# A change to a kernel

A Trainium2 kernel in Tile. Each change is traced through the code before it is run; then its result is given, and at the end why.

## The inputs

From the reference program:

~~~python
D_MODEL = 1024
BATCH = 1
SEQ = 128
DEPTH = 2
DEC_BATCH = 1
DEC_SEQ = 512
PAST_LEN = 128
GRID_W = 64
HEAD_DIM = 64
NA_HEADS = 4
NA_WIN_R = 8
NA_WIN_C = 16
MLA_HEADS = 4
MLA_NOPE = 64
MLA_ROPE = 32
MLA_V = 64
MLA_Q_RANK = 192
MLA_KV_RANK = 128
SWA_HEADS = 4
SWA_KV_HEADS = 2
SWA_WINDOW = 128
SWA_BLOCK = 128
POOL_WINDOWS = (2, 4, 8, 16)
POOL_GROUP = 64
N_POOL = len(POOL_WINDOWS)
POOL_WIDTH = N_POOL * POOL_GROUP
BRANCH_W = 256
N_BRANCH = 4
D_FF = 2752
CONV_W = 3
Q_BLOCK = 128
ROPE_BASE = 10000.0
EPS = 1e-6
NEG_INF = -1e30
ATT_SCALE = HEAD_DIM ** -0.5
MLA_SCALE = (MLA_NOPE + MLA_ROPE) ** -0.5
IN_A = 3 * NA_HEADS * HEAD_DIM
IN_B = MLA_Q_RANK + MLA_KV_RANK + MLA_ROPE
IN_C = (SWA_HEADS + 2 * SWA_KV_HEADS) * HEAD_DIM
IN_D = POOL_WIDTH
IN_DIM = IN_A + IN_B + IN_C + IN_D
kernel_name = 'hybrid_diffusion_prefix_trunk_step'
~~~

The reference program's inputs, by name, type and shape:

~~~text
x_prompt: float32 [1, 128, 1024]
x_sample: float32 [1, 512, 1024]
cache_na_k: float32 [1, 2, 128, 4, 64]
cache_na_v: float32 [1, 2, 128, 4, 64]
cache_mla_ckv: float32 [1, 2, 128, 128]
cache_mla_krope: float32 [1, 2, 128, 32]
cache_swa_k: float32 [1, 2, 128, 2, 64]
cache_swa_v: float32 [1, 2, 128, 2, 64]
c: float32 [1, 1024]
c_ctx: float32 [1024]
w_mod: float32 [2, 1024, 6144]
b_mod: float32 [2, 6144]
g_attn_pre: float32 [2, 1024]
g_attn_post: float32 [2, 1024]
g_ffn_pre: float32 [2, 1024]
g_ffn_post: float32 [2, 1024]
w_in: float32 [2, 1024, 1888]
w_gate: float32 [2, 1024, 4096]
b_gate: float32 [2, 4096]
na_rpb: float32 [2, 4, 15, 31]
mla_q_norm: float32 [2, 192]
mla_w_uq: float32 [2, 192, 384]
mla_kv_norm: float32 [2, 128]
mla_w_ukv: float32 [2, 128, 512]
swa_sink: float32 [2, 4]
pool_w: float32 [2, 4, 64, 64]
pool_scale: float32 [2, 256]
w_branch: float32 [2, 4, 256, 1024]
w_out: float32 [2, 1024, 1024]
ffn_w_up: float32 [2, 1024, 5504]
ffn_conv: float32 [2, 3, 5504]
ffn_w_down: float32 [2, 2752, 1024]
~~~

## The kernel

This version passes the check below. Parts that the changes do not touch are left out, as marked.

~~~python
import contextlib
import itertools
import numpy as np
import concourse.bacc as bacc
import concourse.bass as bass
import concourse.tile as tile
from concourse import mybir
from concourse.bass_utils import run_bass_kernel_spmd
F32 = mybir.dt.float32
F32R = mybir.dt.float32r
AF = mybir.ActivationFunctionType
ALU = mybir.AluOpType
# ... lines 13 to 15 left out
D = 1024
KT = 8
DEPTH = 2
NT = 5
TOK = 640
# ... lines 21 to 26 left out
NEG = -1e30
GRP = (4, 4, 4, 4, 6)
BLOCKS = ((0, 1), (1, 1), (2, 2), (4, 2), (6, 2))
# ... lines 30 to 36 stand in the diff
       'g_ffn_pre', 'g_ffn_post', 'w_in', 'w_gate', 'b_gate', 'na_rpb', 'mla_q_norm', 'mla_w_uq',
       'mla_kv_norm', 'mla_w_ukv', 'swa_sink', 'pool_w', 'pool_scale', 'w_branch', 'w_out',
# ... lines 39 to 46 stand in the diff
    out = np.zeros((128, C_N), f)
    p = np.arange(128)
    out[p, C_ID + p] = 1
    for g in range(4):
        for e in range(2):
            out[32 * g + e, C_SEL + 2 * (g // 2) + e] = 1
    def rope(half, pos):
        inv = f(10000.0) ** (-np.arange(half, dtype=f) / f(half))
        ang = pos.astype(f)[:, None] * inv.astype(f)[None, :]
        return np.cos(ang).astype(f), np.sin(ang).astype(f)
    t = np.arange(512)
    for half, c0, s0 in ((16, C_COSC, C_SINC), (8, C_COSB, C_SINB)):
        cr, sr = rope(half, t // 64)
        cc, sc = rope(half, t % 64)
        cos = np.concatenate([cr, cr, cc, cc], 1)
        sin = np.concatenate([-sr, sr, -sc, sc], 1)
# ... lines 63 to 72 stand in the diff
    for tile_i in range(2):
        for g in range(2):
            win = (2, 4, 8, 16)[tile_i * 2 + g]
            rows = slice(64 * g, 64 * g + 64)
            for e in range(8):
                lo = max(e - win // 2, 0)
                hi = e - win // 2 + win
                out[rows, C_COR + 16 * tile_i + e] = f(win) / f(hi - lo)
# ... lines 81 to 83 left out
                out[rows, C_COR + 16 * tile_i + 8 + e] = f(win) / f(hi - lo)
            out[rows, C_INV + tile_i] = f(1.0) / f(win)
    return out
def columns(v, r0=0, rows=8):
    return v[..., :512].rearrange("p (c r) -> p r c", r=8)[:, r0:r0 + rows, :]
class Kernel:
    def __init__(self, nc, tc, i, o, cst, depth=DEPTH):
# ... lines 91 to 97 stand in the diff
            kw['space'] = space
        if side is not None:
            kw['side'] = side
        return self.tc.tile_pool(name=name, bufs=bufs, reuse_waits="tile", **kw)
    def t(self, pool, shape, tag, dt=F32, bufs=None):
        self.uid += 1
        kw = {} if bufs is None else {'bufs': bufs}
        return pool.tile(list(shape), dt, tag=tag, name=f"{tag}_{self.uid}", **kw)
# ... lines 106 to 108 left out
        raw = self.t(self.rawp, [128, 1024], "raw", bufs=2)
# ... lines 110 to 114 left out
    def parts(self, loaded):
        raw, a, b = loaded
        n = a * b
        w = self.t(self.wp, [128, 2, 1024], "w", F32R)
        self.split(w[:, 0, :n], w[:, 1, :n], raw[:, :n])
        v = w[:, :, :n].rearrange("p s (a b) -> p s a b", b=b)
        return v[:, 0], v[:, 1]
# ... lines 122 to 136 left out
    def run(self):
        nc, tc = self.nc, self.tc
        from contextlib import ExitStack
        with ExitStack() as es:
            es.enter_context(nc.allow_low_precision("operands split exactly into two float32r parts"))
# ... lines 142 to 149 left out
            nc.scalar.dma_start(out=self.cst[:, :C_COSC], in_=self.cst_dram[:, :C_COSC])
            self.ident = self.cst[:, C_ID:C_ID + 128]
            self.mhalf = self.t(self.cp, [128, 1], "mhalf")
            nc.gpsimd.memset(self.mhalf, -0.5)
            self.xin = [self.i['x_sample'][0, 128 * t:128 * t + 128, :] for t in range(4)]
# ... lines 155 to 163 stand in the diff
            banks = self.start()
            hold = lambda: self.t(self.ap, [128, 2, 5, 128], "pt", bufs=1).rearrange("p a b n -> p (a b n)")[:, :512]
# ... lines 166 to 169 left out
    def start(self):
        nc, i = self.nc, self.i
        L = self.lay[0]
        mc = L['mc']
        x = self.acc.rearrange("p (t n) -> p t n", t=NT)
        sel = self.cst[:, C_SEL:C_SEL + 4]
        with self.pool("start", bufs=8) as sp:
            sc = self.t(sp, [128, KT, 32], "sc", bufs=1)
            nc.gpsimd.memset(sc, 0.0)
# ... lines 179 to 197 stand in the diff
                src = i['w_in'][0, 128 * k0:128 * k0 + n, NC0:NC0 + 512].rearrange("(k p) n -> p k n", p=128)
                units.append(self.unit(src, nk, 512))
                ps = self.ps("py")
                for k in range(0, KT, 2):
                    for g in range(4):
                        nc.tensor.matmul(ps[32 * g:32 * g + 32, :n], lhsT=sc[:, k + g % 2, :],
                                         rhs=ws[g // 2][:, k + g % 2, :], start=k == 0, stop=k == KT - 2,
                                         tile_position=(0, 32 * g))
                rows = self.t(sp, [128, 256], "rows", bufs=2)
                copied = nc.scalar.copy(rows[:, :n], ps[:, :n]).ins
                tr = self.ps("tr")
                for b in range(nk):
                    nc.tensor.matmul(tr[:, 4 * b:4 * b + 4], lhsT=rows[:, 128 * b:128 * b + 128], rhs=sel, start=True,
                                     stop=True)
                tv = tr[:, :4 * nk].rearrange("p (b h s) -> p h s b", b=nk, h=2)
                ks = slice(k0, k0 + nk)
                col = lambda v: v[:, ks].unsqueeze(1).to_broadcast([128, 2, nk])
# ... lines 215 to 219 left out
                self.modulate_block(ks, x)
                if q:
# ... lines 222 to 227 stand in the diff
            for t in range(NT):
                self.nat_step(banks[t], t, block[0] + a, hi[:, a, :], lo[:, a, :])
    def modulate_block(self, ks, x):
# ... lines 231 to 234 left out
        for j, kk in enumerate(range(ks.start, ks.stop)):
            ch = slice(128 * kk, 128 * kk + 128)
# ... lines 237 to 240 left out
            for s, o, n, src in ((0, 0, 512, ps), (1, 512, 128, last[:, 128 * j:128 * j + 128])):
                a, b = mc[:, 0, 0, s, kk:kk + 1], mc[:, 0, 1, s, kk:kk + 1]
# ... lines 243 to 246 left out
            self.split(self.hT[:, 0, kk, :], self.hT[:, 1, kk, :], f[:, j, :])
    def cond(self):
# ... lines 249 to 256 stand in the diff
        self.transpose(ps[:, :16], th, self.ident[:16, :16])
        self.sc = self.t(self.cp, [128, KT, 2], "silu_c")
# ... lines 259 to 273 left out
    def params(self, l):
        nc, i = self.nc, self.i
        L = {'l': l}
# ... lines 277 to 320 left out
    def mod_bank(self, l, b, hold, late=0):
# ... lines 322 to 328 left out
        ps = self.ps("py")
        for k in range(KT):
            ahead = load(k + 1) if k + 1 < KT else None
            for g in range(4):
                nc.tensor.matmul(ps[32 * g:32 * g + 2, :], lhsT=self.sc[:, k, :], rhs=w[:, 512 * g:512 * g + 512],
                                 start=k == 0, stop=k == KT - 1, tile_position=(0, 32 * g))
            if k == KT - 1:
                rows = hold()
                self.mod_rows(l, b, ps, rows)
# ... lines 338 to 341 left out
        self.mod_columns(l, b, rows)
    def between(self, gen, mod):
        for took in gen:
            yield took
            if next(mod, None):
                yield 850
    def before(self, n, gen, other):
# ... lines 349 to 354 stand in the diff
            next(steps, None)
        self.drain(steps)
    def mod_rows(self, l, b, ps, rows):
        nc = self.nc
        L = self.lay[l]
        nc.gpsimd.memset(rows, 0.0)
        for g in range(4):
            r = slice(32 * g, 32 * g + 2)
            j, h = 2 * b + g // 2, g % 2
            (nc.vector.tensor_copy if g % 2 else nc.scalar.copy)(rows[r, :], ps[r, :])
            if j % 3 == 2:
                nc.scalar.dma_start(out=L['mod'][j // 3, :, 4 * h:4 * h + 4, :].rearrange("s k p -> s (k p)"),
                                    in_=rows[r, :])
    def mod_columns(self, l, b, rows):
        nc = self.nc
        L = self.lay[l]
# ... lines 371 to 385 left out
    def mod_gate(self, l, half):
        nc, i = self.nc, self.i
        L = self.lay[l]
# ... lines 389 to 407 left out
    def normed(self, y, xt, junk):
# ... lines 409 to 411 left out
        r = self.rstd(ss, D)
        nc.vector.tensor_scalar(y, xt, r, None, op0=ALU.mult)
    def modulate(self, t, y, f, L, half):
        nc = self.nc
        s = 0 if t < 4 else 1
        mc = L['mc']
        c = slice(128 * t, 128 * t + 128)
        for q in range(2):
            ps = self.ps("tr")
            pv = ps.rearrange("p (k n) -> p k n", k=4)
            for k in range(4):
                self.transpose(pv[:, k, :], y[:, 128 * (4 * q + k):128 * (4 * q + k) + 128], self.ident)
            fq = f[:, 512 * q:512 * q + 512].rearrange("p (k n) -> p k n", k=4)
            for k in range(4):
                kk = 4 * q + k
                a, b = mc[:, half, 0, s, kk:kk + 1], mc[:, half, 1, s, kk:kk + 1]
                if q == 0:
                    nc.scalar.activation(fq[:, k, :], pv[:, k, :], AF.Identity, scale=a, bias=b)
# ... lines 430 to 444 stand in the diff
            out.append([])
            for h in range(2):
# ... lines 447 to 449 left out
                out[s].append(g)
        return out
    def nat_step(self, ps, t, k, hi, lo):
# ... lines 453 to 456 left out
        nc.tensor.matmul(ps, lhsT=hT[:, 1, k, c], rhs=hi, start=False, stop=k == KT - 1)
# ... lines 458 to 467 left out
    def tposed(self, ps, u, c, k0=0, k1=KT):
# ... lines 469 to 475 left out
    def sweep(self, weights_outer, parts, offs):
# ... lines 477 to 484 left out
        if weights_outer:
# ... lines 486 to 489 left out
            yield from pss
# ... lines 491 to 496 left out
    def win(self, l, c0, n, a):
        src = self.i['w_in'][l, :, c0:c0 + n].rearrange("(k p) n -> p k n", p=128)
        return [self.unit(src[:, a * u:a * u + a, :], a, n) for u in range(KT // a)]
    def attention_phase(self, l, mod, banks):
        nc, i, tc = self.nc, self.i, self.tc
        mod = [(), ()] if mod is None else mod
        self.early = {}
        L = self.lay[l]
        left = self.pool("att_l", side="left")
        lp = left.__enter__()
        with self.pool("att_r", side="right") as ap:
            self.ap, self.lp = ap, lp
# ... lines 509 to 544 stand in the diff
                left = self.pool("out_l", side="left")
                lp = left.__enter__()
                self.mT = self.t(lp, [128, 2, KT, TOK], "mT", F32R)
                gen = iter(mod[1])
                self.drain(self.gates(l, 1, yB, gen, self.small(l), last=True))
                self.drain(gen)
# ... lines 551 to 554 left out
        left.__exit__(None, None, None)
    def weave(self, chain, fill):
        over = 0
        for want in chain:
            want -= over
            while want > 0:
                took = next(fill, None)
                if took is None:
                    break
                want -= took
            over = max(0, -want)
    def late_y(self, gen):
        made = []
        def y():
            if not made:
                self.drain(gen)
# ... lines 571 to 573 left out
    def drain(self, gen):
        for _ in gen:
            pass
    def pipeline(self, steps, first, second):
        before = None
        steps = list(steps) + [None]
        if steps[0].prepare():
            yield 2000
        for step, after in zip(steps, steps[1:] + [None]):
            if before is not None:
                for _ in before.transposes():
                    yield 1400
            if step is not None:
                step.scores(0)
            yield max(first, getattr(step, "lead", 0))
            if step is not None:
                step.scores(1)
            if after is not None:
                after.prepare()
            if before is not None:
                before.products()
            yield second
            before = step
# ... lines 597 to 600 left out
    def rope(self, out, x, heads, half, t, cos0, sin0, tmp, last=True):
# ... lines 602 to 619 left out
        for tiles, us in (((0, 1), (0, 1)), ((0, 1), (2, 3)), ((2,), range(4)), ((3,), range(4)), ((4,), range(4))):
# ... lines 621 to 626 left out
    def proj_c(self, l, banks, out):
# ... lines 628 to 631 left out
        ql = self.low_queries(self.t(lp, [128, 2816], "ql", F32R)[:, :2560])
        kk = self.t(lp, [128, 3328], "cb", F32R)[:, 0:1792].rearrange("p (j n) -> p j n", j=2)
        v = self.t(self.ap, [128, 6, 128], "vc")
        ck = self.probs()
# ... lines 636 to 647 left out
        before = None
# ... lines 649 to 675 left out
    def low_queries(self, ql):
        ql = ql.rearrange("p (j a n) -> p j a n", j=2, a=2)
# ... lines 678 to 688 left out
    def split_keys(self, kk, src):
        nc = self.nc
        for j in range(2):
            r, o = self.HALF[j], self.HALF[1 - j]
            last = nc.scalar.copy(kk[j][r], src[r]).ins
            nc.vector.tensor_tensor(out=kk[j][o], in0=src[r], in1=kk[j][r].bitcast(F32), op=ALU.subtract)
        return last
    def project_a(self, l, c0, take):
        u = self.win(l, c0, 128, 8)[0]
        for q, (o, n) in enumerate(CHA):
            ps = self.ps("mm")
            for k in range(0, KT, 4):
                self.tposed(ps[:, :n], u, (o, n), k, k + 4)
                yield 12 * (n / 2.4 + 2.5)
# ... lines 703 to 709 stand in the diff
        nc.scalar.dma_start(out=ck, in_=i['cache_na_k'][0, l].rearrange("t h d -> t (h d)"))
        nc.scalar.dma_start(out=v[:, 5, :], in_=i['cache_na_v'][0, l].rearrange("t h d -> t (h d)"))
        vT = self.t(self.ap, [128, 2304], "bias", bufs=1)[:, :2 * TOK].rearrange("p (a n) -> p a n", a=2)
# ... lines 713 to 736 stand in the diff
            def queries(src, place, q):
                self.split_queries(*[[place(w[:, j, m]) for j in range(2)] for w in (x, ql)], src)
            yield from self.project_a(l, 128 * m, queries)
            for w in (x, ql):
                nc.gpsimd.tensor_copy(out=w[:, :, m, 512:576], in_=w[:, :, m, 0:64])
        kc = self.t(self.ap, [128, 256], "kc")
        kk = self.t(lp, [128, 3072], "slab", F32R, bufs=2).rearrange("p (a j n) -> p a j n", a=2, j=2)
        for m in range(2):
            def keys(src, place, q):
                self.split_keys([place(kk[:, m, j, :640]) for j in range(2)], src)
                if q == 2:
                    nc.vector.tensor_copy(kc[:, 128 * m:128 * m + 128], src)
                elif q == 0:
                    tr = self.ps("tr")
                    self.transpose(tr[:, :128], ck[:, 128 * m:128 * m + 128], self.ident)
                    self.split_keys([kk[:, m, j, 640:768] for j in range(2)], tr[:, :128])
            yield from self.project_a(l, 256 + 128 * m, keys)
        def finish():
            tr = self.ps("tr")
            for m in range(2):
                self.transpose(tr[:, 128 * m:128 * m + 128], kc[:, 128 * m:128 * m + 128], self.ident)
# ... lines 758 to 764 stand in the diff
        xp = [S[:, W * k:W * k + W] for k in range(2)]
        sa, sb = [S[:, 2 * W + W * k:2 * W + W * k + W] for k in range(2)]
        dl = [x[:, 8:656] for x in xp]
        pw = S[:, 4 * W:4 * W + 256].rearrange("p (a n) -> p a n", a=2)
        nc.gpsimd.memset(pw, 0.0)
        for g in range(4):
            q = 64 * (g % 2)
            nc.scalar.dma_start(out=pw[q:q + 64, g // 2, q:q + 64], in_=i['pool_w'][l, g])
        out += [pw, dl, xp, sa, sb]
        for m in range(2):
            x = xp[m]
            u = self.win(l, ND0 + 128 * m, 128, 8)[0]
            for z0 in (0, 520, 656):
                nc.gpsimd.memset(x[:, z0:z0 + 8], 0.0)
            for o, n in CH:
                pk = self.ps("mm")
# ... lines 781 to 795 stand in the diff
                                        in1=a[p0:, j0 + dpl:j1 + dpl], op=ALU.add)
            add(sa, x, 1, 664, 1, 0)
            yield
            add(sb, sa, 2, 663, 1, 1, 0 if m else 64)
            yield
            if m:
                add(sa, sb, 4, 661, 2, 2)
                yield
                add(sb, sa, 8, 657, 4, 4, 64)
                yield
            nc.scalar.copy(sb[0:64, 8:656], sa[0:64, 8:656])
            for o, st, k in ((8, 520, 0), (512, 136, 8)):
                for e in range(2):
                    v = sb[:, o + st * e:o + st * e + 8]
                    nc.vector.tensor_tensor(out=v, in0=v, in1=self.cst[:, C_COR + 16 * m + k:C_COR + 16 * m + k + 8],
                                            op=ALU.mult)
                yield
            nc.vector.scalar_tensor_tensor(out=dl[m], in0=sb[:, 8:656], scalar=self.cst[:, C_INV + m:C_INV + m + 1],
                                           in1=x[:, 8:656], op0=ALU.mult, op1=ALU.subtract)
            yield
    def mix(self, l, D, y):
        nc = self.nc
        pw, dl = D[:2]
        for m in range(2):
            sc = self.lay[l]['pscale'][:, m:m + 1]
            for o, n, d0 in ((0, 512, 0), (512, 128, 520)):
                pk = self.ps("tr")
                nc.tensor.matmul(pk[:, :n], lhsT=pw[:, m, :], rhs=dl[m][:, d0:d0 + n], start=True, stop=True)
# ... lines 824 to 830 stand in the diff
        nc.vector.reciprocal(rc, den)
# ... lines 832 to 860 left out
    def mark(self, x):
        return self.nc.gpsimd.tensor_copy(out=self.stat(1, "mark"), in_=x.bitcast(F32)).ins
# ... lines 863 to 870 left out
    def att_c(self, l, C, y):
        x, ql, kk, v = C
        sink = self.lay[l]['sink']
        def qk(h, t, c):
            j, a = h // 2, h % 2
            ct = slice(128 * t, 128 * t + 128)
            return (x[:, j, a, ct], kk[:, j, c]), (ql[:, j, a, ct], kk[:, j, c])
        ctx = Context(self, lambda h: qk(h, 4, slice(768, 896)), lambda h: v[:, 5, 64 * (h // 2):64 * (h // 2) + 64], ((0, 1), (2, 3)),
                      lambda h: (h % 2, h // 2), 1.0, sink, y, 0)
        steps = [StepC(self, qk, v, sink, y, a, t) for a in range(2) for t in range(4)]
        steps[0].lead = 2500
        yield from self.pipeline(steps[:4] + [ctx] + steps[4:], *FILL[0])
    def bias_tables(self, l):
        nc, i = self.nc, self.i
        r = self.row(124)
        z, raw = r[0:60], r[64:124, 0:31]
        rpb = i['na_rpb'][l, 0]
        nc.gpsimd.dma_start(out=raw, in_=bass.AP(rpb.tensor, rpb.offset + 14 * 31, [[15 * 31, 4], [-31, 15], [1, 31]]))
        nc.gpsimd.memset(z, NEG)
        nc.gpsimd.tensor_copy(out=z[:, 16:32], in_=raw[:, 22:6:-1])
        nc.gpsimd.tensor_copy(out=z[:, 64:95], in_=raw[:, ::-1])
        zi = self.t(self.dp, [15, 4, 48], f"zi{l}")
        ze = self.t(self.dp, [15, 4, 32], f"ze{l}")
        nc.gpsimd.dma_start(out=zi.rearrange("d h u -> h d u"), in_=z[:, 0:48])
        nc.gpsimd.dma_start(out=ze.rearrange("d h u -> h d u"), in_=z[:, 64:96])
        T = self.t(self.ap, [128, 2304], "bias", bufs=1)
        mid = T[:, :1408].rearrange("p (r u) -> p r u", u=176)
        edge = T[:, 1408:].rearrange("p (r u) -> p r u", u=112)
        for r in range(8):
            src = zi[r]
            nc.gpsimd.dma_start(out=mid[r:128:8], in_=bass.AP(src.tensor, src.offset, [[1, 16], [192, 8], [1, 176]]))
            src = ze[r]
            for e in range(2):
                nc.gpsimd.dma_start(out=edge[64 * e + r:64 * e + 64:8],
# ... lines 905 to 917 stand in the diff
        L = self.lay[l]
        B = self.t(lp, [128, 3328], "cb")
        cqT = B[:96, 0:1280].rearrange("p (a n) -> p a n", a=2)
        ckT = B[:, 1280:2048]
        kr = [B[96:128, c:c + 768].bitcast(F32R) for c in (0, 2048)]
        wq = B[:96, 2048:2816].rearrange("p (a n) -> p a n", a=2)
        wkv = B[:, 2816:3328]
# ... lines 925 to 931 left out
        def turn(s, t):
# ... lines 933 to 935 left out
            ck = slice(o, o + 128)
# ... lines 937 to 970 left out
        before = None
# ... lines 972 to 990 left out
    def heads_b(self, l, B, g, out, vB=None):
# ... lines 992 to 1019 left out
        before = None
        for t in range(NT):
# ... lines 1022 to 1027 left out
            if before is not None:
# ... lines 1029 to 1031 left out
            if t < 4:
# ... lines 1033 to 1036 left out
                self.rope(rp[:, 64:128], rp[:, 0:64], 2, 8, t, C_COSB, C_SINB, rp[:, 128:192])
                nc.gpsimd.tensor_copy(out=x, in_=rp[:, 64:128].rearrange("p (h d) -> p h d", d=32))
            before = s
# ... lines 1040 to 1046 stand in the diff
            vh = lambda j, b, g=g, vB=vB: vB[:, b, 128 * g + 64 * j:128 * g + 64 * j + 64]
            steps += [StepB(self, Latent(self, qT, kT, t), vh, y, g, t) for t in range(4)]
            own = Latent(self, qT, kT, 4)
# ... lines 1050 to 1056 stand in the diff
    def branch_load(self, l, br, a):
        src = self.i['w_branch'][l, br]
        if br == 2:
            rows = [src[64 * h:64 * h + 64, :].unsqueeze(1) for h in (a, a + 2)]
        else:
            rows = src[128 * a:128 * a + 128, :].unsqueeze(1)
        return self.load(rows, 1, D)
    def gates(self, l, br, y, mod=(), small=(), first=False, last=False, after=None):
        nc = self.nc
        L = self.lay[l]
        mod, small = iter(mod), iter(small)
        if br in self.early:
            wb, ahead = self.early.pop(br)
        else:
# ... lines 1071 to 1080 stand in the diff
            ths = []
            for o, n in CH:
                pg = self.ps("mm")
                for k0, k1 in ((0, 3), (3, 6), (6, 8)):
                    self.tposed(pg[:, :n], u, (o, n), k0, k1)
                    yield 3 * (k1 - k0) * (n / 2.4 + 2.5)
                th = self.t(self.ap, [128, 384], "th", bufs=2)
                self.anchor = nc.scalar.activation(th[:, :n], pg[:, :n], AF.Tanh, scale=0.5,
                                                   bias=L['bh'][:, 8 * br + m:8 * br + m + 1]).ins
                ths.append(th)
# ... lines 1091 to 1096 stand in the diff
                        early = ready[1:]
                    for extra in (mod, small):
                        if next(extra, None):
                            yield 850
            for (o, n), th in zip(CH, ths):
                pb = self.ps("mm")
                cs = slice(o, o + n)
                ms = slice(128 * m, 128 * m + 128)
                for a in range(2):
                    hi, lo = wb[a]
# ... lines 1107 to 1111 left out
                if first:
# ... lines 1113 to 1118 left out
                if last:
                    self.split(self.mT[:, 0, m, cs], self.mT[:, 1, m, cs], mg, 0.5)
            if m + 1 < KT:
                ahead = ready[0]
            elif ready:
                self.early[after] = early + ready, self.parts(first_gate)
            self.unit_open = False
            yield 0
    def chain(self, x, src, r, dst, last=False):
        nc = self.nc
        for c, q in ((slice(0, D // 2), nc.scalar), (slice(D // 2, D), nc.sync)) if last else ((slice(0, D), nc.scalar),):
            nc.vector.scalar_tensor_tensor(out=x[:, c], in0=src[:, c], scalar=r, in1=x[:, c], op0=ALU.mult, op1=ALU.add)
            q.dma_start(out=dst[:, c], in_=x[:, c])
    def out_phase(self, l, rp):
        nc, i = self.nc, self.i
        L = self.lay[l]
        G = self.gains(l, 0, rp, "gain", 512, 4)
        yb = self.acc[:, :NT * D].rearrange("p (t n) -> p t n", t=NT)
        ss = self.t(self.st, [128, NT, 2], "fss")
        x_src = self.xin if l == 0 else self.lay[l - 1]['x2']
        for half in range(2):
            units = [self.unit(i['w_out'][l, 256 * u:256 * u + 256, 512 * half:512 * half + 512].rearrange(
                "(a p) n -> p a n", p=128), 2, 512) for u in range(4)]
            if half == 0:
                xs = [self.t(rp, [128, D], "x", bufs=4) for _ in range(4)]
# ... lines 1144 to 1146 left out
            pss = self.sweep(half == 0, [(self.mT[:, 0, k], self.mT[:, 1, k], units[k // 2][0][:, k % 2],
                                          units[k // 2][1][:, k % 2]) for k in range(KT)],
                             [128 * t for t in range(NT)])
            for t, ps in enumerate(pss):
# ... lines 1151 to 1154 left out
                if half == 1:
                    s1 = self.stat(1, "ss")
                    nc.gpsimd.tensor_tensor(out=s1, in0=ss[:, t, 0:1], in1=ss[:, t, 1:2], op=ALU.add)
                    r = self.rstd(s1, D)
                    if t + 4 < NT:
                        xs.append(self.t(rp, [128, D], "x", bufs=4))
# ... lines 1161 to 1168 stand in the diff
        nxt = l + 1 if l + 1 < self.depth else None
        hold = lambda: self.t(self.fp, [128, 512], "rows", bufs=1)
        mod = itertools.chain(*[self.mod_bank(nxt, b, hold, 2) for b in range(3)]) if nxt is not None else iter(())
        left = self.pool("ffn_l", side="left")
        gp = left.__enter__()
# ... lines 1174 to 1176 left out
        yb = self.acc[:, :NT * D].rearrange("p (t n) -> p t n", t=NT)
        f0 = 0
        pend = None
        for g, n in enumerate(GRP):
            gt = []
            ks = list(range(f0, f0 + n))
            if g == 0:
                params = self.params(nxt) if nxt is not None else iter(())
                next(params, None)
                gt += self.up_pair(l, ks[:2])
                ks = ks[2:]
                self.drain(params)
# ... lines 1189 to 1206 left out
        left.__exit__(None, None, None)
    def up_pair(self, l, ks):
        nc, i = self.nc, self.i
        L = self.lay[l]
        w = i['ffn_w_up'][l].rearrange("(k p) n -> p k n", p=128)
        work = []
        for k in ks:
            if k < 21:
                us = [(self.unit(w[:, :, s * D_FF + 128 * k:s * D_FF + 128 * k + 128], KT, 128), s) for s in range(2)]
            else:
                us = [(self.unit_pair(w), 0)]
            for u, s in us:
                ub = self.t(self.fp, [128, 643], "ub", bufs=4)
                nc.gpsimd.memset(ub[:, 0:1], 0.0)
                nc.gpsimd.memset(ub[:, 513:514], 0.0)
# ... lines 1222 to 1227 stand in the diff
                if ci == 0:
                    nc.scalar.copy(ub[:, 1:385], ps[:, :384])
# ... lines 1230 to 1258 left out
    def unit_pair(self, w):
        nc = self.nc
        raw = self.t(self.rawp, [128, 1024], "raw", bufs=2)
# ... lines 1262 to 1264 left out
        wt = self.t(self.wp, [128, 2, 1024], "w", F32R)
# ... lines 1266 to 1268 left out
    def down(self, l, g, f0, gts):
        nc, i = self.nc, self.i
        L = self.lay[l]
# ... lines 1272 to 1277 left out
        for half in range(2):
            hs = slice(512 * half, 512 * half + 512)
            units = []
            for a in range(0, len(gts), 2):
# ... lines 1282 to 1284 left out
                rows = i['ffn_w_down'][l]
# ... lines 1286 to 1295 left out
            for t, ps in enumerate(pss):
# ... lines 1297 to 1307 left out
                if half == 1:
# ... lines 1309 to 1314 left out
                    self.chain(x, yb[:, t, :], r, x_dst[t], last=l == self.depth - 1 and t == NT - 1)
                    if l + 1 < self.depth:
                        self.prenorm(t, x, self.lay[l + 1], 0)
        self.prenorm_rest()
    def residual(self, t, L):
        if t == 2:
            x = self.t(self.fp, [128, D], "x", bufs=1)
        else:
            x = self.t(self.gp, [128, 2 * 642], "gT", bufs=8)[:, :D]
# ... lines 1324 to 1326 left out
    def unit_ragged(self, rows, k, hs):
        nc = self.nc
        raw = self.t(self.rawp, [128, 1024], "raw", bufs=2)
        nc.sync.dma_start(out=raw[:, :512], in_=rows[128 * k:128 * k + 128, hs])
        nc.sync.dma_start(out=raw[:64, 512:], in_=rows[128 * k + 128:128 * k + 192, hs])
        wt = self.t(self.wp, [128, 2, 1024], "w", F32R)
        self.split(wt[:, 0, :512], wt[:, 1, :512], raw[:, :512])
# ... lines 1334 to 1339 stand in the diff
        self.groups, self.place, self.scale, self.sink, self.y, self.k0 = groups, place, scale, sink, y, k0
        self.nh = sum(len(g) for g in groups)
    def prepare(self):
        pass
    def scores(self, part):
# ... lines 1345 to 1349 left out
        for g in self.groups:
# ... lines 1351 to 1354 left out
            nc.vector.tensor_reduce(nm[:, g[0]:g[-1] + 1:max(1, g[-1] - g[0])], sc[:, :len(g), :], axis=AX, op=ALU.max,
                                    negate=sink is None)
        if sink is not None:
# ... lines 1358 to 1381 left out
        py = K.ps("py")[:, :128 * m].rearrange("p (a n) -> p a n", a=m)
# ... lines 1383 to 1388 left out
class Step:
    def prepare(self):
# ... lines 1391 to 1398 left out
            K.py = K.ps("py")
# ... lines 1400 to 1403 left out
class StepA(Step):
    def __init__(self, K, qk, v, tables, y, g, t):
        self.K, self.qk, self.v, self.tables, self.y, self.g, self.t = K, qk, v, tables, y, g, t
        self.lead = 0 if t else A_LEAD[g]
        self.blocks = (t, t + 1, 5) if t < 3 else (0, 5)
# ... lines 1409 to 1411 left out
    def scores(self, part):
# ... lines 1413 to 1420 left out
        at = [sc.rearrange("p (b n) -> p b n", b=3) for sc in scs]
# ... lines 1422 to 1427 left out
        by = lambda x: x.rearrange("p (c r) -> p c r", r=8)
# ... lines 1429 to 1445 left out
            K.py = K.ps("py")
        py = K.py[:, 128 * t:128 * t + 128]
# ... lines 1448 to 1454 left out
        by = lambda x: x.rearrange("p (c r) -> p c r", r=8)
        y = self.y()
        yv = [y[:, s, g, :512].rearrange("p (r c) -> p c r", c=64) for s in range(2)]
        for c0, n, p0 in ((8, 48, 0), (56, 8, 384), (0, 8, 448)):
            src = by(K.py[:, p0:p0 + 8 * n])
            K.split(yv[0][:, c0:c0 + n], yv[1][:, c0:c0 + n], src)
class StepC(Step):
    SPANS = ((0, 384), (0, 512), (256, 512), (384, 384))
    BLOCKS = ((0, 1, 2), (0, 1, 2, 3), (2, 3, 4, 0), (3, 4, 0))
    MASKS = (((256, 1),), ((128, 0), (384, 1)), ((0, 0), (256, 1)), ((0, 0),))
    def __init__(self, K, qk, v, sink, y, g, t):
        self.K, self.qk, self.v, self.sink, self.y, self.g, self.t = K, qk, v, sink, y, g, t
        self.blocks = self.BLOCKS[t]
    def v_of(self, j, b):
        return self.v[:, b, 64 * j:64 * j + 64]
    def scores(self, part):
# ... lines 1471 to 1474 left out
        k0, n = self.SPANS[t]
# ... lines 1476 to 1479 left out
        for j, sc in enumerate(scs):
            for o, w in self.MASKS[t]:
                c0 = C_TN if w else C_TP
# ... lines 1483 to 1489 left out
class Latent:
    def __init__(self, K, qT, kT, t):
        self.K, self.qT, self.kT, self.t = K, qT, kT, t
    def prepare(self):
# ... lines 1494 to 1502 left out
class StepB(Step):
    blocks = (0, 1, 2, 3, 4)
    def __init__(self, K, own, v_of, y, g, t):
        self.K, self.own, self.v_of, self.y, self.g, self.t = K, own, v_of, y, g, t
        self.prepare = own.prepare
# ... lines 1508 to 1549 left out
~~~

## The check

Each version is built for the chip and then run in the instruction-level simulator with its race detector on. The run must end, and the outputs must be finite and agree with the reference within bounds. A version can fail by a data race, a semaphore race, a deadlock, NaN or inf, wrong values, a read of memory that it has not written, or a refusal by the build. The simulator fills memory that was never written with NaN and refuses most reads of bytes that still belong to an earlier tile. Tile gives a tile its slot at its first write; tiles of one tag take their slots in the order in which the code first writes them, while other ready work may be reordered; a deadlock over slots is found when the kernel is built.

## Change 1, to the kernel above

~~~diff
--- before.py
+++ after.py
@@ -30,7 +30,8 @@
 PROJ_C_FILL = 3450
 A_LEAD = (3000, 4000)
 DMA_SCRATCH = 4096
-FILL = ((1100, 3100), (1500, 3900), (2700, 2700))
+FILL = ((1100, 3100), (1300, 3600))
+GATES = 8 * 30 * (640 / 2.4 + 2 * 2.5)
 PSB = {'mm': 3, 'sc': 2, 'tr': 2, 'py': 1}
 INS = ['x_prompt', 'x_sample', 'cache_na_k', 'cache_na_v', 'cache_mla_ckv', 'cache_mla_krope',
        'cache_swa_k', 'cache_swa_v', 'c', 'c_ctx', 'w_mod', 'b_mod', 'g_attn_pre', 'g_attn_post',
@@ -39,8 +40,8 @@
        'ffn_w_up', 'ffn_conv', 'ffn_w_down']
 OUTS = [(1, 128, 1024), (1, 512, 1024), (1, 2, 128, 4, 64), (1, 2, 128, 4, 64), (1, 2, 128, 128),
         (1, 2, 128, 32), (1, 2, 128, 2, 64), (1, 2, 128, 2, 64)]
-C_ID, C_SEL, C_COSC, C_SINC, C_COSB, C_SINB, C_WIN, C_TP, C_TN, C_COR, C_INV = np.cumsum(
-    [0, 128, 4, 256, 256, 128, 128, 64, 128, 128, 32]).tolist()
+C_ID, C_SEL, C_COSC, C_SINC, C_COSB, C_SINB, C_TP, C_TN, C_COR, C_INV = np.cumsum(
+    [0, 128, 4, 256, 256, 128, 128, 128, 128, 32]).tolist()
 C_N = C_INV + 2
 def constants():
     f = np.float32
@@ -63,10 +64,6 @@
         w = 4 * half
         for tab, o in ((cos, c0), (sin, s0)):
             out[:, o:o + 4 * w] = tab.reshape(4, 128, w).transpose(1, 0, 2).reshape(128, 4 * w)
-    c = p % 64
-    start = np.clip(c - 8, 0, 48)[:, None]
-    w = 63 - np.arange(64)[None, :]
-    out[:, C_WIN:C_WIN + 64] = np.where((w >= start) & (w < start + 16), 0.0, NEG)
     i, j = p[:, None], p[None, :]
     out[:, C_TP:C_TP + 128] = np.where(j >= i, 0.0, NEG)
     out[:, C_TN:C_TN + 128] = np.where(j <= i, 0.0, NEG)
@@ -91,7 +88,7 @@
         self.nc, self.tc, self.i, self.o, self.depth = nc, tc, i, o, depth
         self.cst_dram = cst
         self.uid = 0
-        self.normal = None
+        self.normal = []
     def pool(self, name, bufs=1, space=None, side=None):
         kw = {}
         if space is not None:
@@ -155,9 +152,6 @@
             self.xin.append(self.i['x_prompt'][0])
             self.hT = self.t(self.hp, [128, 2, KT, TOK], "hT", F32R)
             self.acc = self.t(self.hp, [128, KT * TOK], "acc")
-            x = self.acc.rearrange("p (t n) -> p t n", t=NT)
-            for t in range(NT):
-                nc.sync.dma_start(out=x[:, t, :], in_=self.xin[t])
             self.cond()
             self.lay = []
             self.drain(self.params(0))
@@ -179,19 +173,15 @@
             nc.vector.tensor_copy(sc[:, :, 0:2], self.sc)
             banks = [self.ps("mm" if t < 3 else "sc") for t in range(NT)]
             units = []
+            first = self.start_weights(sp, 0)
+            for t in range(NT):
+                nc.sync.dma_start(out=x[:, t, :], in_=self.xin[t])
             for t in range(NT):
                 junk = self.t(self.hp, [128, 2, 1280], "yx", bufs=2)[:, 0, :D]
                 self.normed(x[:, t, :], x[:, t, :], junk)
             for q, (k0, nk) in enumerate(BLOCKS):
                 n = 128 * nk
-                ws = []
-                for h in range(2):
-                    if h == 0 or nk == 2:
-                        wt = self.t(sp, [128, KT, 256], "w")
-                    w = wt[:, :, 128 * h:128 * h + 128] if nk == 1 else wt
-                    c0 = 1024 * h + 128 * k0
-                    nc.sync.dma_start(out=w, in_=i['w_mod'][0, :, c0:c0 + n].rearrange("(k p) n -> p k n", p=128))
-                    ws.append(w)
+                ws = self.start_weights(sp, q) if q else first
                 if q == len(BLOCKS) - 1:
                     with self.tc.issue_after(copied):
                         nc.scalar.dma_start(out=self.cst[:, C_COSC:], in_=self.cst_dram[:, C_COSC:])
@@ -222,6 +212,18 @@
                     self.start_products(banks, BLOCKS[q - 1], units[q - 1])
             self.start_products(banks, BLOCKS[-1], units[-1])
         return banks
+    def start_weights(self, sp, q):
+        k0, nk = BLOCKS[q]
+        n = 128 * nk
+        ws = []
+        for h in range(2):
+            if h == 0 or nk == 2:
+                wt = self.t(sp, [128, KT, 256], "w")
+            w = wt[:, :, 128 * h:128 * h + 128] if nk == 1 else wt
+            c0 = 1024 * h + 128 * k0
+            self.nc.sync.dma_start(out=w, in_=self.i['w_mod'][0, :, c0:c0 + n].rearrange("(k p) n -> p k n", p=128))
+            ws.append(w)
+        return ws
     def start_products(self, banks, block, unit):
         hi, lo = unit
         for a in range(block[1]):
@@ -249,8 +251,8 @@
         nc = self.nc
         raw = self.t(self.rawp, [128, 1024], "raw", bufs=2)[:16]
         rows, th = raw[:, :128], raw[:, 128:256]
-        nc.scalar.dma_start(out=rows[0:8, :], in_=self.i['c'].rearrange("o (k p) -> (o k) p", p=128))
-        nc.scalar.dma_start(out=rows[8:16, :], in_=self.i['c_ctx'].rearrange("(k p) -> k p", p=128))
+        nc.sync.dma_start(out=rows[0:8, :], in_=self.i['c'].rearrange("o (k p) -> (o k) p", p=128))
+        nc.sync.dma_start(out=rows[8:16, :], in_=self.i['c_ctx'].rearrange("(k p) -> k p", p=128))
         nc.scalar.activation(th, rows, AF.Tanh, scale=0.5)
         nc.vector.scalar_tensor_tensor(out=th, in0=th, scalar=1.0, in1=rows, op0=ALU.add, op1=ALU.mult)
         ps = self.ps("tr")
@@ -349,6 +351,9 @@
         yield from itertools.islice(gen, n)
         self.drain(other)
         yield from gen
+    def in_turn(self, gen, other):
+        for took in gen:
+            yield took + next(other, 0)
     def with_steps(self, gen, steps):
         for took in gen:
             yield took
@@ -430,15 +435,14 @@
                 else:
                     nc.vector.tensor_scalar(fq[:, k, :], pv[:, k, :], a, b, op0=ALU.mult, op1=ALU.add)
             self.split(self.hT[:, 0, 4 * q:4 * q + 4, c], self.hT[:, 1, 4 * q:4 * q + 4, c], fq)
-    def prenorm(self, t, x, L, half):
+    def prenorm(self, t, x, L, half, keep=1):
         y = self.t(self.hp, [128, 2, 1280], "yx", bufs=2)[:, 0, :D]
         self.normed(y, x, y)
-        self.prenorm_rest()
-        self.normal = t, y, y, L, half
-    def prenorm_rest(self):
-        if self.normal is not None:
-            self.modulate(*self.normal)
-        self.normal = None
+        self.normal.append((t, y, y, L, half))
+        self.prenorm_rest(keep)
+    def prenorm_rest(self, keep=0):
+        while len(self.normal) > keep:
+            self.modulate(*self.normal.pop(0))
     def gains(self, l, half, pool, tag, width, bufs):
         out = []
         for s in range(2):
@@ -509,36 +513,38 @@
             with tc.manual_schedule(engines={mybir.EngineType.PE}):
                 yD = self.new_y()
                 C, A, D, B, H0, H1 = [], [], [], [], [], []
-                self.unit_open = False
+                self.unit_open = self.deep = False
                 first_mod = iter(mod[0])
-                gen = self.between(self.mix_proj(l, D), first_mod)
-                gen_v = self.with_steps(self.values_a(l, A), self.mix_sums(D))
+                gen = self.between(self.mix_proj(l, D, self.mix_sums(D, 0)), first_mod)
+                gen_v = self.values_a(l, A, self.mix_sums(D, 1), self.mix(l, D, yD))
                 self.weave(self.proj_c(l, banks, C), itertools.chain(gen, gen_v))
                 self.drain(gen)
                 yC = self.new_y()
                 next(first_mod, None)
                 self.acc = self.t(self.hp, [128, KT * TOK], "acc")
                 self.merged = self.acc.rearrange("p (k n) -> p k n", k=KT)
-                gen_d = self.mix(l, D, yD)
-                gD = self.gates(l, 3, yD, first=True, after=2)
+                gD = Fill(self.gates(l, 3, yD, first=True, after=2), GATES)
+                turns = self.turn_values(l, A)
                 gen_v = self.before(2, gen_v, first_mod)
-                self.weave(self.att_c(l, C, lambda: yC), itertools.chain(gen_v, gen_d, gD))
-                self.drain(itertools.chain(gen_v, gen_d))
+                self.weave(self.att_c(l, C, lambda: yC), itertools.chain(gen_v, self.with_steps(gD, turns)))
+                self.drain(gen_v)
+                self.drain(turns)
                 while self.unit_open:
                     next(gD)
                 gen = self.queries_keys_a(l, A)
-                self.weave(self.proj_b(l, B), itertools.chain(gen, gD))
+                gen = self.in_turn(gen, gD)
+                self.weave(self.proj_b(l, B), gen)
                 self.drain(gen)
-                A.pop()()
-                gC = self.gates(l, 2, yC, after=0)
+                self.deep = True
+                gC = Fill(self.gates(l, 2, yC, after=0), GATES)
                 yA = self.late_y(gD)
                 self.weave(self.att_a(l, A, yA), itertools.chain(gD, gC))
                 yA = yA()
-                gA = self.gates(l, 0, yA, after=1)
+                gA = Fill(self.gates(l, 0, yA, after=1), GATES)
                 self.weave(self.heads_b(l, B, 0, H0), itertools.chain(gC, gA))
                 self.weave(self.heads_b(l, B, 1, H1, H0[2]), itertools.chain(gC, gA))
                 yB = self.late_y(gC)
-                self.weave(self.att_b(l, (H0, H1), yB), itertools.chain(gC, gA))
+                self.weave(self.att_b(l, (H0, H1), yB, gC.left + gA.left), itertools.chain(gC, gA))
                 yB = yB()
                 self.drain(gA)
                 left.__exit__(None, None, None)
@@ -703,7 +709,7 @@
             take(ps[:, :256].rearrange("p (r c) -> p r c", c=64), lambda w: columns(w, 4 * q, 4), q)
             if q:
                 take(ps[:, 256:384], lambda w: w[:, -128:], 2)
-    def values_a(self, l, out):
+    def values_a(self, l, out, sums, mix):
         nc, i = self.nc, self.i
         v = self.t(self.lp, [128, 6, 256], "v")
         ck = self.t(self.ap, [128, 256], "ck")
@@ -713,24 +719,32 @@
         for m in range(2):
             def values(src, place, q):
                 (nc.vector.tensor_copy if q == 1 else nc.scalar.copy)(place(vT[:, m]), src)
-            yield from self.project_a(l, 512 + 128 * m, values)
-        wb = []
+            for took in self.project_a(l, 512 + 128 * m, values):
+                yield took
+                if m:
+                    next(mix, None)
+                else:
+                    next(sums, None)
+                    next(sums, None)
+            self.drain(sums)
+        self.drain(mix)
+        self.early[3] = [self.parts(self.branch_load(l, 3, a)) for a in range(2)], self.parts(self.gate_load(l, 3, 0))
+        out += [v, ck, vT]
+    def turn_values(self, l, out):
+        nc = self.nc
+        v, ck, vT = out
         for b in range(NT):
-            if b in (0, 2):
-                wb.append(self.parts(self.branch_load(l, 3, b // 2)))
-            elif b == 4:
-                self.early[3] = wb, self.parts(self.gate_load(l, 3, 0))
             tv = self.ps("tr")
             for m in range(2):
                 self.transpose(tv[:, 128 * m:128 * m + 128], vT[:, m, 128 * b:128 * b + 128], self.ident)
             (nc.vector.tensor_copy if b % 2 else nc.scalar.copy)(v[:, b, :], tv[:, :256])
-            yield 2 * 109
+            yield
         nc.gpsimd.dma_start(out=self.o[3][0, l].rearrange("t h d -> t (h d)"), in_=v[:, 4, :])
-        self.tables = self.bias_tables(l)
-        out += [v, ck]
+        with self.tc.issue_after(self.mark(v[:, 4, 0:1])):
+            self.tables = self.bias_tables(l)
     def queries_keys_a(self, l, out):
         nc, lp = self.nc, self.lp
-        v, ck = out
+        v, ck, vT = out
         x = self.t(lp, [128, 3072], "slab", F32R, bufs=2)[:, :2816].rearrange("p (j a n) -> p j a n", j=2, a=2)
         ql = self.low_queries(self.t(lp, [128, 2816], "ql", F32R))
         for m in range(2):
@@ -758,7 +772,7 @@
             nc.vector.tensor_copy(kc, tr[:, :256])
             nc.gpsimd.dma_start(out=self.o[2][0, l].rearrange("t h d -> t (h d)"), in_=kc)
         out[:] = [x, ql, kk, v, finish]
-    def mix_proj(self, l, out):
+    def mix_proj(self, l, out, sums):
         nc, i, lp = self.nc, self.i, self.lp
         S = self.t(lp, [128, 3072], "slab", bufs=2)
         W = 664
@@ -781,15 +795,18 @@
                 for k in range(0, KT, 4):
                     self.tposed(pk[:, :n], u, (o, n), k, k + 4)
                     yield 12 * (n / 2.4 + 2.5)
+                    if m:
+                        next(sums, None)
                 if o == 0:
                     nc.scalar.copy(x[:, 8:392], pk[:, :384])
                 else:
                     nc.scalar.copy(x[:, 392:520], pk[:, :128])
                     nc.scalar.copy(x[:, 528:656], pk[:, 128:256])
-    def mix_sums(self, D):
+        self.drain(sums)
+    def mix_sums(self, D, tile_m):
         nc = self.nc
         pw, dl, xp, sa, sb = D
-        for m in range(2):
+        for m in (tile_m,):
             x = xp[m]
             def add(out, a, j0, j1, dm, dpl, p0=0):
                 nc.vector.tensor_tensor(out=out[p0:, j0:j1], in0=a[p0:, j0 - dm:j1 - dm],
@@ -824,7 +841,7 @@
                 nc.scalar.activation(y[:, 0, m, o:o + n], pk[:, :n], AF.Copy, scale=sc)
                 nc.vector.scalar_tensor_tensor(out=y[:, 1, m, o:o + n], in0=pk[:, :n], scalar=sc,
                                                in1=y[:, 0, m, o:o + n].bitcast(F32), op0=ALU.mult, op1=ALU.subtract)
-                yield 4 * n / 2.4
+                yield
     def normalize(self, P, den, n):
         nc = self.nc
         rc = self.stat(2, "rc")
@@ -905,13 +922,15 @@
                                     in_=bass.AP(src.tensor, src.offset + 8 - 8 * e, [[1, 8], [128, 8], [1, 112]]))
         return mid, edge
     def att_a(self, l, A, y):
-        x, ql, kk, v = A
+        x, ql, kk, v, finish = A
+        yield 4500
         def qk(g, j, t, c):
             ct = slice(64 + 128 * t, 192 + 128 * t)
             return (x[:, j, g, ct], c(kk[:, g, j, :])), (ql[:, j, g, ct], c(kk[:, g, j, :]))
         ctx = Context(self, lambda h: qk(h // 2, h % 2, 4, lambda v: v[:, 512:640]), lambda h: v[:, 4, 64 * h:64 * h + 64], ((0, 2), (1, 3)), lambda h: (h // 2, h % 2), 1.0,
                       None, y, 0)
         steps = [StepA(self, qk, v, self.tables, y, g, t) for g in range(2) for t in range(4)]
+        steps[0].prepare = finish
         yield from self.pipeline(steps + [ctx], *FILL[1])
     def proj_b(self, l, out):
         nc, i, lp = self.nc, self.i, self.lp
@@ -1040,7 +1059,7 @@
         yield 2000
         turn(before, NT - 1)
         out += [qT, kT, vB]
-    def att_b(self, l, H, y):
+    def att_b(self, l, H, y, fill):
         steps = []
         for g in range(2):
             qT, kT, vB = H[g]
@@ -1050,7 +1069,8 @@
             steps.append(Context(self, lambda h, own=own: own.qk(h, slice(640, 768)), lambda h, vh=vh: vh(h, 5),
                                  ((0, 1),), lambda h: (0, h), MLA_SCALE, None, y, g))
             steps[-1].prepare = own.prepare
-        yield from self.pipeline(steps, *FILL[2])
+        each = (fill - 2000) / (len(steps) + 1) / 2
+        yield from self.pipeline(steps, each - 700, each - 700)
     def gate_load(self, l, br, m):
         c = br * D + 128 * m
         return self.load(self.i['w_gate'][l, :, c:c + 128].rearrange("(k p) n -> p k n", p=128), KT, 128)
@@ -1071,10 +1091,13 @@
             wb = [self.parts(self.branch_load(l, br, a)) for a in range(2)]
             ahead = self.parts(self.gate_load(l, br, 0))
         next(mod, None)
+        pending = []
         for m in range(KT):
             self.unit_open = True
             u = ahead
-            loads = [self.gate_load(l, br, m + 1)] if m + 1 < KT else []
+            loads, pending = pending, []
+            if m + 1 < KT and not loads:
+                loads.append(self.gate_load(l, br, m + 1))
             if after is not None and m >= KT - 2:
                 loads.append(self.branch_load(l, after, m + 2 - KT))
             ready = []
@@ -1091,6 +1114,8 @@
                 if o == 0:
                     with self.tc.high_priority(60):
                         ready = [self.parts(x) for x in loads]
+                    if self.deep and m + 2 < KT:
+                        pending = [self.gate_load(l, br, m + 2)]
                     if m == KT - 1 and ready:
                         first_gate = self.gate_load(l, after, 0)
                     if m == KT - 2:
@@ -1161,8 +1186,7 @@
                         nc.scalar.dma_start(out=xs[-1], in_=x_src[t + 4])
                     x = xs[t]
                     self.chain(x, yb[:, t, :], r, L['x1'][t])
-                    self.prenorm(t, x, L, 1)
-        self.prenorm_rest()
+                    self.prenorm(t, x, L, 1, 2 if t == NT - 1 else 1)
     def ffn_phase(self, l):
         nc, i = self.nc, self.i
         L = self.lay[l]
@@ -1222,6 +1246,8 @@
                 nc.gpsimd.memset(ub[:, 642:643], 0.0)
                 work.append((k, s, u, ub))
         for ci, (o, n) in enumerate(CH):
+            if ci:
+                self.prenorm_rest()
             for k, s, u, ub in work:
                 ps = self.ps("mm")
                 self.tposed(ps[:, :n], u, (o, n))
@@ -1334,6 +1360,15 @@
         self.split(wt[:64, 0, 512:], wt[:64, 1, 512:], raw[:64, 512:])
         v = wt.rearrange("p s (a b) -> p s a b", b=512)
         return v[:, 0], v[:, 1]
+class Fill:
+    def __init__(self, gen, left):
+        self.gen, self.left = gen, left
+    def __iter__(self):
+        return self
+    def __next__(self):
+        took = next(self.gen)
+        self.left -= took
+        return took
 class Context:
     def __init__(self, K, qk, v_of, groups, place, scale, sink, y, k0):
         self.K, self.qk, self.v_of = K, qk, v_of
~~~

### Trace

1. Hunks in order.
- `FILL`, `GATES`: numbers only.
- `C_WIN`: 64 columns leave the `cst` layout.
- `self.normal`: now a list.
- `x` loads move from `run` into `start`, behind `start_weights(sp, 0)`. Tag "w" of the start pool.
- `cond`: two loads change from the scalar to the sync queue.
- `in_turn`: new merger of two generators.
- `prenorm`: `keep` argument, tag "yx" (bufs=2).
- `attention_phase`: new weave order, `Fill`, `turn_values`, `deep`.
- `values_a`/`mix_proj`/`mix_sums`/`mix`: sums and mix run inside projections. Tags "slab", "bias", PSUM "tr" and "mm".
- `bias_tables`: now behind `issue_after(mark)`.
- `att_a`: leading yield, `finish` as a prepare. `att_b`: computed fill.
- `gates`: `pending` raw tile (tag "raw", bufs=2).
- `out_phase`/`up_pair`: last modulations deferred.

2. Constants. Old list after `C_SINB`: 128 (width of SINB), 64 (WIN), 128, 128, 32. The new list has 11 offsets from `[0,128,4,256,256,128,128,128,128,32]`, which is 10 values for 10 names. C_TP = 900, C_TN = 1028, C_COR = 1156, C_INV = 1188. All writers use the names. No printed line reads `C_WIN` any more. The band of the neighbourhood window sits in `z` of `bias_tables` by `memset(z, NEG)`.

3. Start. Does every weight tile exist? BLOCKS has nk = 1,1,2,2,2. For nk=1, `h == 0` allocates and h=1 reuses `wt`; for nk=2 both allocate. Tiles: 1+1+2+2+2 = 8, the pool's bufs=8. `first` is used at q=0 (`if q else first`), so no block is loaded twice. The `x` DMAs are traced before `self.normed(x[:, t, :]...)`, so the read has a writer. `cond` and `params` are not handed `acc` in the printed lines.

4. Deferred prenorm. Out phase: t=0 appends and keeps 1; t=1,2,3 modulate 0,1,2. At t=4, keep=2 and the list is [3,4], so nothing is modulated. Two "yx" tiles are live, and bufs=2. Then `up_pair` at ci=0 reads tokens 0..383, tiles 0..2, all modulated. At ci=1 `prenorm_rest()` modulates 3 and 4, before the matmuls over tokens 384..639. `down` ends with `prenorm_rest()` with keep=0. The pending `y` lives in `hp`, so leaving the out pools does not touch it. That place closes.

5. Mix sums, tile 0. Is `D` filled at the unpack? `out += [pw, dl, xp, sa, sb]` precedes the loops, and `next(sums)` needs m=1. By then x[0]'s copies are issued. m=1 gives 2 chunks x 2 = 4 nexts against 5 yields; `self.drain(sums)` ends it. `dl[0]` is written in place of `xp[0]` alone. Tile 1: `values_a` starts only when `gen` is exhausted, so `xp[1]` is complete. Four yields at m=0 give 8 nexts against 7 yields; drained again before `mix`. `sa`/`sb` are shared, but tile 0's sums are over in program order and the tracker orders the rest.

6. Mix. `next(mix)` first occurs at m=1, after all sums. It writes PSUM "tr" while project_a's "mm" group is open; two live tiles never share a bank, so `start=True` clears no bits of the open group (the Trainium skill's PSUM page bounds the clear to the bank written). `yD` is complete after `self.drain(mix)`, before `gD` starts.

7. `turn_values`. `v, ck, vT = out` runs on first next. In the chain, gD comes after `gen_v`; on the early exit `drain(gen_v)` comes before `drain(turns)`. So A holds three entries. `queries_keys_a` unpacks three as well, then sets five; `att_a` unpacks five. `early[3]` exists before gD's first next. `T` of tag "bias" (bufs=1) is first written by DMAs traced after the last transpose of `vT`, since `bias_tables` follows the b loop. The mark depends on `v[:, 4]`, written by an ACT copy of an earlier PE transpose; nothing earlier needs the tables, so the added Pool edges make no cycle.

8. Discarded wrapper. When the weave over att_c stops, `with_steps(gD, turns)` is dropped. Does this close gD? It only iterates a `Fill`, still referenced, and `turns` is still named. `while self.unit_open: next(gD)` then finishes the unit.

9. `in_turn`. Each of 16 project_a yields advances gD once. PSUM "mm": project_a holds one open, gates holds one open, with 3 buffers. What proj_b takes is in left-out lines. Raw slots: at m=6 gates holds two raws (`gate_load(7)`, `branch_load`) until the o==0 parts, three yields later. If project_a's `win` falls between, its raw and its "w" are ahead of those parts in tag order: raw3 waits for raw1, whose split writes a "w" that comes after raw3's. That would be a cycle. Does it happen? `win` comes at tooks 1, 5, 9, 13. A unit that starts at next 1 reaches its parts in next 4, before took 5, so it is safe. A second unit's start depends on yields in left-out lines, as does the m at which gD arrives. If gD is past m=6, at most one raw is pending. Not decided by the printed lines.

10. The same question for "w" slots: gates holds wb (2), `u`, and the next unit, and project_a one more, so five, and at m=6 a branch part makes six. The bufs of `wp` are left out. The tail of a gates run already holds wb, `u`, two branch parts and then a gate, which suggests a generous count, but no printed line proves it.

11. `deep`. m=0: loads empty, so `gate_load(1)`; pending = gate 2. m=1: loads = [gate 2]. m=5: pending = gate 7. m=6: loads = [gate 7, branch 0], two raws; `m + 2 < KT` is false. m=7: [branch 1], then `first_gate`. `ready[0]` is gate m+1 at every m up to 6, and `early = ready[1:]` holds. If the flag flips mid-gD, the empty pending falls back to `gate_load(m + 1)`. No unit is skipped or doubled.

12. `finish`. As `steps[0].prepare` it replaces `Step.prepare`, which StepB also replaces, so that base method carries nothing essential. It writes `kc` and its output after all keys are traced. `Fill.__next__` raises StopIteration plainly, so `next(gD, 0)` and chain work. In `att_b` there are 10 steps; `each - 700` may be negative, and `weave` only turns it into `over`.

13. Weighing. Data flow, orders and indices close. The riskiest new access is the deferred write of `hT` tiles 3 and 4 beside ci=0 reads; `if ci: self.prenorm_rest()` closes it. What stays open is a slot cycle in step 9 or 10, only possible and resting on unseen counts. The forecast is a pass, with a deadlock at build as the main alternative.

Verdict before the run: it passes the check (chance of passing: 72 in 100).

### Result

The version deadlocked.

~~~text
DeadlockException: Deadlock detected!
Tile row_904_5430 (needed by I-5431, InstMemset from kernel.py::310) is waiting for a slot of tag 'row' of pool 'stat' (bufs=1); all of that tag's slots are held by row_884_5242.
Tile raw_395_2525 (needed by I-2526, InstDMACopy from kernel.py::110) is waiting for a slot of tag 'raw' of pool 'raw' (bufs=2); all of that tag's slots are held by raw_390_2451, raw_391_2453.
Tile slab_562_3592 (needed by I-3673, InstTensorCopy from kernel.py::1033) is waiting for a slot of tag 'slab' of pool 'att_l' (bufs=2); all of that tag's slots are held by slab_341_2084, slab_386_2419.
If the tiles on a line above must be live at the same time, raise bufs= for their tag or give some of them another tag.
  line 1581, in kernel: with tile.TileContext(nc) as tc:
~~~

## Trying a fix

Step 9 found this cycle: raw_390 and raw_391 are the two raws that gates loads at m=6, and raw_395 is the next `win` of project_a, placed before `ready`. The rows for row_904 and slab_562 likely follow. A repair can leave `win` one raw slot.

~~~diff
--- before.py
+++ after.py
@@ -1099,6 +1099,4 @@
             if m + 1 < KT and not loads:
                 loads.append(self.gate_load(l, br, m + 1))
-            if after is not None and m >= KT - 2:
-                loads.append(self.branch_load(l, after, m + 2 - KT))
             ready = []
             ths = []
@@ -1115,4 +1113,6 @@
                     with self.tc.high_priority(60):
                         ready = [self.parts(x) for x in loads]
+                        if after is not None and m >= KT - 2:
+                            ready.append(self.parts(self.branch_load(l, after, m + 2 - KT)))
                     if self.deep and m + 2 < KT:
                         pending = [self.gate_load(l, br, m + 2)]
~~~

Up to `ready`, gates now holds only the gate's raw, so `win` takes the second slot and its split runs first. The branch raw is loaded after the gate's split is traced and is split at once; the order within `ready` stays. The count of "w" slots is unseen: two branch parts, `u`, the gate, a branch part and project_a's unit can reach six. Layer 1 may also meet other positions. A pass is more likely than not. Chance of passing: 73 in 100.

The patched version passed the check.

The run confirms that a cycle went through the second raw held up to `ready`; the patched version was not run on a chip. It does not name the owners of the three raws. That raw_390 and raw_391 are those of gates at m=6 fits the printed loads and the pass of the patch, while "the next `win` of project_a" for raw_395 rests partly on left-out lines of `proj_b`. Nor does it give the "w" count. The patch cures the fault and gives up the early start of the branch load; `in_turn` stays whole.

## Why change 1 failed

Tiles of one tag are first written in code order, a rule that the check states. At m=6 the unit holds both raws until its `parts`. A load in that gap would write its "w" before those of the pending `parts`, yet would need a raw that only they free. Before the change, `itertools.chain(gen, gD)` ran gD only after `queries_keys_a` was used up, and `while self.unit_open` had closed any unit begun earlier, so no `win` of `project_a` could fall between a unit's loads and its `parts`.

On a chip. The build stops while the instructions are being ordered, so no program exists and nothing reaches a chip.

The trace in hindsight. Step 9 described the cycle, then left it undecided. It checked only a unit starting at next 1. The unit's yields are eight plus `yield 0`, nine nexts per unit when mod and small add none. A unit begun at next 1 is then followed by one begun at next 10, and `win` comes at took 13, before that unit's `parts` at next 13. The printed loop holds nothing that keeps the two apart.

Step 9 also weighed only the loads of `project_a`. `weave(self.proj_b(l, B), gen)` lets `proj_b` run between any two nexts, and whether it loads through `raw` there stands in left-out lines, so "it is safe" did not follow even for next 1. Step 13 then ranked the open cycle below a pass.

Step 12's inference that `Step.prepare` "carries nothing essential" because StepB replaces it was unsound, though the patched version keeps `steps[0].prepare = finish` and passes. The "w" shortage of step 10 does not stop the patched version. Step 2's "11 offsets" is a miscount: the new list has ten values for ten names, as the same sentence goes on to say, and the offsets it derives are right.

To carry over. When a change interleaves generators that load through one two-slot tag, list every point where one generator suspends holding unsplit loads. Ask at each whether any other generator can load there, and require that the code either forbids it or leaves a slot free for it.
